# A change to a kernel

A Trainium2 kernel in Tile for eight cores. Each change is traced through the code before it is run; then its result is given, and at the end why.

## The inputs

From the reference program:

~~~python
D_MODEL = 1024
BATCH = 1
SEQ = 1024
DEPTH = 1
CHUNK = 64
D_MIX = D_MODEL
A_WIDTH = 512
A_GROUPS = 4
A_GROUP_DIM = A_WIDTH // A_GROUPS
A_BLOCK = 128
B_HEADS = 8
B_HEAD_DIM = 64
B_WIDTH = B_HEADS * B_HEAD_DIM
B_KV_DIM = B_HEAD_DIM
IDX_HEADS = 8
IDX_DIM = 64
TOPK_MAX = 256
Q_BLOCK = 128
NORM_EPS = 1e-6
NEG = -1e30
IN_SIZES = (A_WIDTH, A_WIDTH, A_WIDTH,
            B_WIDTH, B_KV_DIM, B_KV_DIM, B_WIDTH,
            IDX_HEADS * IDX_DIM, IDX_DIM, IDX_HEADS)
D_IN = 3272
kernel_name = "hybrid_sgu_dsa_chunk_causal_block"
_drawn_inputs = setup_float32
def setup_float32(seed: int = 0) -> dict:
    key = jax.random.key(0)
    ks = jax.random.split(key, 11)
    f32 = jnp.float32
    return {
        "x": jax.random.normal(ks[0], (BATCH, SEQ, D_MODEL), f32),
        "norm_gain": 1.0 + 0.02 * jax.random.normal(ks[1], (DEPTH, D_MODEL), f32),
        "w_in": jax.random.normal(ks[2], (DEPTH, D_MODEL, D_IN), f32) * D_MODEL ** -0.5,
        "sgu_norm_gain": 1.0 + 0.02 * jax.random.normal(ks[3], (DEPTH, A_WIDTH), f32),
        "sgu_w": jax.random.normal(ks[4], (DEPTH, A_GROUPS, A_BLOCK, A_BLOCK), f32) * A_BLOCK ** -0.5,
        "sgu_b": 1.0 + 0.1 * jax.random.normal(ks[5], (DEPTH, A_GROUPS, A_BLOCK), f32),
        "q_norm_gain": 1.0 + 0.02 * jax.random.normal(ks[6], (DEPTH, B_HEAD_DIM), f32),
        "k_norm_gain": 1.0 + 0.02 * jax.random.normal(ks[7], (DEPTH, B_HEAD_DIM), f32),
        "idx_k_norm_gain": 1.0 + 0.02 * jax.random.normal(ks[8], (DEPTH, IDX_DIM), f32),
        "branch_norm_gain": 1.0 + 0.02 * jax.random.normal(ks[9], (DEPTH, D_MIX), f32),
        "w_out": jax.random.normal(ks[10], (DEPTH, D_MIX, D_MODEL), f32) * D_MIX ** -0.5,
    }
def setup_float32(seed=0):
    import zlib
    import numpy as np
    out = dict(_drawn_inputs(seed))
    spreads = {}
    factors = {'sgu_norm_gain': 8.0,
     'sgu_b': 2.994,
     'q_norm_gain': 8.0,
     'k_norm_gain': 8.0,
     'branch_norm_gain': 5.554}
    for name, (base, spread) in spreads.items():
        noise = np.random.default_rng([zlib.crc32(name.encode()), seed]).standard_normal(out[name].shape)
        drawn = base * np.exp(spread * noise) if base else spread * noise
        out[name] = __import__('jax').numpy.asarray(drawn.astype(out[name].dtype))
    for name, factor in factors.items():
        out[name] = (out[name] * factor).astype(out[name].dtype)
    return out
def setup_inputs():
    return {k: jnp.asarray(v).astype(jnp.bfloat16) for k, v in setup_float32(0).items()}
~~~

## The kernel

This version passes the check below.

~~~python
import numpy as np
import ml_dtypes
from statistics import NormalDist
import concourse.bass as bass
from concourse import mybir
from concourse.libnrt import (
    TRN2_NUM_CORES_PER_NODE,
    PhysicalAddress,
    get_dma_mask_from_physical,
    logical_to_physical_core_id,
)
from concourse.kernels.custom_comms.mesh import (
    tile_mesh_allgather_device,
    tile_mesh_alltoall_device,
)
F32 = mybir.dt.float32
F32R = mybir.dt.float32r
BF = mybir.dt.bfloat16
F16 = mybir.dt.float16
ACTF = mybir.ActivationFunctionType
ALU = mybir.AluOpType
AX = mybir.AxisListType
GROUPS = [list(range(8))]
NEG = -1e30
EPS = 1e-6
TOPK = 256
CAPS = [0.5, 0.2, 0.1, 0.05, 0.025]
DAMP = [1.0, 0.8, 0.7, 0.6, 0.5]
AIM = 243.5
def input_shard_spec():
    return {}
def _tables():
    bf = ml_dtypes.bfloat16
    ident = np.eye(128, dtype=np.float32)
    p = np.arange(128)
    em = np.zeros((128, 8, 128), np.float32)
    for b in range(8):
        for q in range(16):
            for h in range(8):
                em[b * 16 + q, b, h * 16 + q] = 1.0
    z = np.zeros((128, 240), np.float32)
    z[p, 112 + p % 16] = 1.0
    cb = np.concatenate([em.reshape(128, 1024), z], 1).astype(bf)
    q1 = (p[:, None] % 16 == p[None, :] % 16).astype(np.float32)
    bm = (p[:, None, None] // 16 == np.arange(8)[None, :, None]).astype(np.float32)
    bm = np.broadcast_to(bm, (128, 8, 8)).reshape(128, 64)
    hm = (p[:, None, None] // 16 == np.arange(8)[None, None, :]).astype(np.float32)
    hm = np.broadcast_to(hm, (128, 8, 8)).reshape(128, 64)
    iota = np.broadcast_to(255.0 - np.arange(24, dtype=np.float32), (128, 24))
    cf = np.concatenate([q1, bm, hm, iota], 1).astype(np.float32)
    corr = np.zeros((8, 128, 128), np.float32)
    adm = np.zeros((8, 128, 1024), np.float32)
    rows = np.zeros((8, 128, 32), np.float32)
    alibi = np.zeros((8, 1, 128), np.float32)
    nd = NormalDist()
    keys = np.arange(1024)
    for c in range(8):
        for i in range(128):
            h, r = i // 16, i % 16
            corr[c, i] = -2.0 * 2.0 ** -(h + 1) * np.maximum(p - (16 * c + r), 0)
            b = i // 16
            tok = 128 * b + 16 * c + r
            n = (tok // 64 + 1) * 64
            adm[c, i] = np.where(keys < n, 0.0, NEG)
            nb = 128.0 * (b + 1)
            if n > TOPK:
                zq = nd.inv_cdf(1 - AIM / n)
                f = nd.pdf(zq)
                kk = 1.0 / (n * f)
                cap = 3e38
            else:
                zq, kk, cap = 0.0, 0.0, -1e29
            rows[c, i, 0] = zq
            rows[c, i, 2] = cap
            rows[c, i, 3] = 512.0 / min(512.0, nb)
            for k, v in enumerate(CAPS):
                kd = DAMP[k] * kk
                rows[c, i, 4 + k] = v + AIM * kd
                rows[c, i, 10 + k] = -v + AIM * kd
                rows[c, i, 16 + k] = AIM * kd
                rows[c, i, 22 + k] = kd
        alibi[c, 0] = 128 * c + p
    pc = np.concatenate([corr, adm], 2).astype(bf)
    return (cb, cf, pc, ident.astype(bf), rows, alibi.astype(np.float16),
            ident.astype(np.float16))
def kernel(tc, ins, outs):
    nc = tc.nc
    x = ins["x"][0]
    w = ins["w_in"][0]
    wo = ins["w_out"][0]
    out = outs[0][0]
    t_cb, t_cf, t_pc, t_id, t_rows, t_alibi, t_id16 = _tables()
    d_cb = nc.inline_tensor(t_cb, name="d_cb")
    d_cf = nc.inline_tensor(t_cf, name="d_cf")
    d_pc = nc.inline_tensor(t_pc, name="d_pc")
    d_id = nc.inline_tensor(t_id, name="d_id")
    d_rows = nc.inline_tensor(t_rows, name="d_rows")
    d_alibi = nc.inline_tensor(t_alibi, name="d_alibi")
    d_id16 = nc.inline_tensor(t_id16, name="d_id16")
    pid = nc.sync.partition_id()
    E = mybir.EngineType
    sb = tc.sbuf_pool(name="sb", bufs=1)
    wk = tc.sbuf_pool(name="wk", bufs=2)
    pp = tc.psum_pool(name="pp", bufs=2)
    order = tc.manual_schedule(engines={E.PE, E.Activation, E.DVE, E.Pool, E.SP})
    with sb as sb, wk as wk, pp as pp, order:
        def S(shape, dt, name):
            tag = {"ma": "vn", "ya": "vg", "sv": "qhl", "GT": "lob", "M": "QI"}.get(name, name)
            return sb.tile(shape, dt, name=name, tag=tag)
        def W(shape, dt, tag, bufs=2):
            return wk.tile(shape, dt, name=tag, tag=tag, bufs=bufs)
        def MM(shape, dt=F32):
            return pp.tile(shape, dt, name="mm", tag="mm", bufs=2)
        def SC(shape, dt=F32):
            return pp.tile(shape, dt, name="sc", tag="sc", bufs=2)
        def powm(out_ap, in_ap, n):
            nc.gpsimd.tensor_tensor(out_ap, in_ap, mh[:, 0:n], ALU.pow)
        def wtile(a, b, name):
            tag = {"w_uv": "big16", "w_iq": "w8a", "w_az": "w8a", "w_q": "w8b"}.get(name, name)
            return sb.tile([128, 8, b - a], BF, name=name, tag=tag)
        def wload(eng, a, b, name, t=None):
            if t is None:
                t = wtile(a, b, name)
            eng.dma_start(out=t[:], in_=w[:, a:b].rearrange("(k p) n -> p k n", p=128))
            return t
        def bload(eng, ap, n, name):
            t = S([128, n], BF, name)
            eng.dma_start(out=t[:], in_=ap.partition_broadcast(128))
            return t
        def core(t):
            return t[bass.ds(pid, 1), :, :].rearrange("o p n -> (o p) n")
        idt = S([128, 128], BF, "idt")
        nc.scalar.dma_start(out=idt[:], in_=d_id[:, :])
        ident = idt[:]
        ng = S([8, 128], BF, "ng")
        nc.scalar.dma_start(out=ng[:], in_=ins["norm_gain"][0].rearrange("(k p) -> k p", p=128))
        xs = S([128, 1024], BF, "xs")
        xv = x.rearrange("(b c r) d -> c b r d", b=8, c=8, r=16)
        nc.sync.dma_start(out=xs[:], in_=xv[bass.ds(pid, 1), :, :, :].rearrange("o b r d -> (o b) r d"))
        xb = S([128, 1024], BF, "xb")
        nc.sync.dma_start(out=xb[:], in_=x[bass.ds(pid * 128, 128), :])
        w_ik = wload(nc.sync, 3200, 3272, "w_ik")
        w_iq = wload(nc.sync, 2688, 3200, "w_iq")
        w_kv = wload(nc.sync, 2048, 2176, "w_kv")
        w_q = wload(nc.sync, 1536, 2048, "w_q")
        fill = S([128, 512], BF, "fill")
        nc.vector.memset(fill[:], 0.0)
        fps = pp.tile([128, 512], F32, name="fps", tag="acc1", bufs=1)
        def warm(n, cols=512):
            for _ in range(n):
                nc.tensor.matmul(fps[:, 0:cols], lhsT=fill[:, 0:128], rhs=fill[:, 0:cols], start=True, stop=True, skip_group_check=True)
        mh = S([128, 8], F32, "mh")
        nc.gpsimd.memset(mh[:], -0.5)
        one1 = S([128, 1], F32, "one1")
        nc.gpsimd.memset(one1[:], 1.0)
        one2 = S([128, 1], F32, "one2")
        nc.gpsimd.tensor_tensor(one2[:], one1[:], mh[:, 0:1], ALU.pow)
        gik = bload(nc.gpsimd, ins["idx_k_norm_gain"][0], 64, "gik")
        gk = bload(nc.gpsimd, ins["k_norm_gain"][0], 64, "gk")
        id16 = S([128, 128], F16, "id16")
        nc.gpsimd.dma_start(out=id16[:], in_=d_id16[:, :])
        gq = bload(nc.gpsimd, ins["q_norm_gain"][0], 64, "gq")
        cf = S([128, 280], F32, "cf")
        nc.gpsimd.dma_start(out=cf[:], in_=d_cf[:, :])
        Q1 = cf[:, 0:128]
        BM = cf[:, 128:192].rearrange("p (a b) -> p a b", a=8)
        HM = cf[:, 192:256].rearrange("p (a b) -> p a b", a=8)
        IO = cf[:, 256:280]
        cb = S([128, 1264], BF, "cb")
        nc.gpsimd.dma_start(out=cb[:], in_=d_cb[:, :])
        EM = cb[:, 0:1024].rearrange("p (b m) -> p b m", b=8)
        Z = cb[:, 1024:1264]
        sendk = S([128, 256], BF, "sendk")
        nc.gpsimd.memset(sendk[64:128, 128:256], 0.0)
        send = S([128, 192], BF, "send")
        nc.gpsimd.memset(send[64:128, 0:128], 0.0)
        QT = S([65, 8, 8, 16], F16, "QT")
        for h in range(8):
            nc.gpsimd.memset(QT[64:65, :, h, :], 2.0 ** -(h + 1))
        mixes = [S([128, 4, 8, 16], BF, "mix%d" % i) for i in range(2)]
        for mx in mixes:
            nc.gpsimd.memset(mx[:], 0.0)
        ones = S([128, 128], F32, "ones")
        nc.gpsimd.memset(ones[:], 1.0 / 128)
        onesr = S([128, 128], F32R, "onesr")
        nc.gpsimd.tensor_copy(onesr[:], ones[:])
        idr = S([128, 128], F32R, "idr")
        nc.gpsimd.tensor_copy(idr[:], ident)
        every = S([128, 8, 1024], BF, "every")
        gkq = S([128, 64], F32, "gkq")
        nc.gpsimd.tensor_tensor(gkq[:], gk[:], gq[:], ALU.mult)
        nc.gpsimd.memset(every[:].bitcast(F32), 0.0)
        nc.sync.dma_start(out=send[64:65, 0:128].bitcast(F16), in_=core(d_alibi))
        rowc = S([128, 32], F32, "rowc")
        nc.sync.dma_start(out=rowc[:], in_=core(d_rows))
        pc = S([128, 1152], BF, "pc")
        nc.sync.dma_start(out=pc[:], in_=core(d_pc))
        corr = pc[:, 0:128]
        admt = pc[:, 128:1152]
        warm(9)
        g8p = pp.tile([128, 8], BF, name="g8p", tag="acc0", bufs=1)
        nc.tensor.transpose(g8p[:], ng[:], idt[0:8, 0:8])
        g8 = S([128, 8], F32, "g8")
        nc.vector.tensor_copy(g8[:], g8p[:])
        junk = S([128, 1024], BF, "junk")
        def transposes(xt):
            ps = MM([128, 8, 128], BF)
            for k in range(8):
                nc.tensor.transpose(ps[:, k, :], xt[:, k * 128:(k + 1) * 128], ident)
            return ps
        def msq(xt, nm):
            ms = S([128, 1], F32, "ms" + nm)
            nc.scalar.activation(junk[:], xt[:], ACTF.Square, scale=1.0 / 32.0, accum_out=ms[:])
            return ms
        def e2of(ms, nm):
            e2 = S([128, 1], F32, "e2" + nm)
            nc.vector.tensor_scalar(e2[:], ms[:], EPS, EPS, ALU.add, ALU.mult)
            return e2
        def rstdof(ms, nm):
            mse = S([128, 1], F32, "mse" + nm)
            nc.gpsimd.tensor_scalar(mse[:], ms[:], EPS, 1.0, ALU.add, ALU.mult)
            rstd = S([128, 1], F32, "rstd" + nm)
            powm(rstd[:], mse[:], 1)
            return rstd
        his = S([128, 8, 128], BF, "his")
        los = S([128, 8, 128], BF, "los")
        hib = S([128, 8, 128], BF, "hib")
        lob = S([128, 8, 128], BF, "lob")
        pts = transposes(xs)
        mss = msq(xs, "s")
        prs = []
        for hf in range(2):
            hs = slice(4 * hf, 4 * hf + 4)
            pr = W([128, 4, 128], F32, "prod")
            nc.vector.tensor_tensor(pr[:], pts[:, hs, :], g8[:, hs].unsqueeze(2).to_broadcast([128, 4, 128]), ALU.mult)
            nc.scalar.copy(his[:, hs, :], pr[:])
            prs.append(pr)
        ptb = transposes(xb)
        for hf in range(2):
            hs = slice(4 * hf, 4 * hf + 4)
            nc.vector.tensor_tensor(los[:, hs, :], prs[hf][:], his[:, hs, :], ALU.subtract)
        prs = []
        for hf in range(2):
            hs = slice(4 * hf, 4 * hf + 4)
            pr = W([128, 4, 128], F32, "prod")
            nc.vector.tensor_tensor(pr[:], ptb[:, hs, :], g8[:, hs].unsqueeze(2).to_broadcast([128, 4, 128]), ALU.mult)
            nc.scalar.copy(hib[:, hs, :], pr[:])
            prs.append(pr)
        msb = msq(xb, "b")
        for hf in range(2):
            hs = slice(4 * hf, 4 * hf + 4)
            nc.vector.tensor_tensor(lob[:, hs, :], prs[hf][:], hib[:, hs, :], ALU.subtract)
        e2s = e2of(mss, "s")
        e2b = e2of(msb, "b")
        def proj(ps, srcs, wt, a, b, first=True, last=True):
            n = 8 * len(srcs)
            i = 0
            for t in srcs:
                for k in range(8):
                    nc.tensor.matmul(ps, lhsT=t[:, k, :], rhs=wt[:, k, a:b], start=(first and i == 0), stop=(last and i == n - 1))
                    i += 1
        warm(9)
        piw = pp.tile([128, 8], F32, name="piw", tag="acc0", bufs=1)
        proj(piw[:], [his, los], w_ik, 64, 72)
        wi = S([128, 8], F32, "wi")
        nc.vector.tensor_copy(wi[:], piw[:])
        wd = S([128, 8, 8], F32, "wd")
        nc.vector.tensor_tensor(wd[:], BM, wi[:].unsqueeze(1).to_broadcast([128, 8, 8]), ALU.mult)
        scq = SC([128, 1024])
        piq = scq[:, 0:512]
        proj(piq, [his], w_iq, 0, 512, last=False)
        sck = SC([128, 1024])
        pik = sck[:, 0:64]
        proj(pik, [hib, lob], w_ik, 0, 64)
        st6 = S([128, nc.vector.BN_STATS_DIM], F32, "st6")
        nc.vector.bn_stats(st6[:], pik)
        mv = S([128, nc.vector.BN_AGGR_DIM], F32, "mv")
        nc.vector.bn_aggr(mv[:], st6[:])
        vr = S([128, 1], F32, "vr")
        nc.vector.tensor_scalar(vr[:], mv[:, 1:2], e2b[:], None, ALU.add)
        rski = S([128, 1], F32, "rski")
        powm(rski[:], vr[:], 1)
        kig = S([128, 64], F32, "kig")
        nc.vector.scalar_tensor_tensor(kig[:], pik, mv[:, 0:1], gik[:], ALU.subtract, ALU.mult)
        pw = pp.tile([128, 8, 8], F32, name="pw", tag="acc0", bufs=1)
        nc.tensor.matmul(pw[:].rearrange("p a b -> p (a b)"), lhsT=Q1, rhs=wd[:].rearrange("p a b -> p (a b)"), start=True, stop=True)
        wm = S([128, 8, 8], F32, "wm")
        nc.vector.tensor_tensor(wm[:], pw[:], HM, ALU.mult)
        wq = S([128, 8], F32, "wq")
        nc.vector.tensor_reduce(wq[:], wm[:], AX.X, ALU.add)
        wsg_ = S([128, 8], F32, "wsgn")
        nc.scalar.activation(wsg_[:], wq[:], ACTF.Sign)
        kih = S([128, 2, 64], BF, "kih")
        nc.vector.tensor_scalar(kih[:], kig[:].unsqueeze(1).to_broadcast([128, 2, 64]), rski[:], None, ALU.mult)
        kil = S([128, 64], BF, "kil")
        nc.vector.scalar_tensor_tensor(kil[:], kig[:], rski[:], kih[:, 0, :], ALU.mult, ALU.subtract)
        proj(piq, [los], w_iq, 0, 512, first=False)
        pkt = pp.tile([128, 2, 128], BF, name="pkt", tag="acc0", bufs=1)
        nc.tensor.transpose(pkt[:, 0, :], kih[:].rearrange("p a d -> p (a d)"), ident)
        nc.tensor.transpose(pkt[0:64, 1, :], kil[:], ident)
        nc.vector.tensor_copy(sendk[:, 0:128], pkt[:, 0, :])
        nc.vector.tensor_copy(sendk[0:64, 128:256], pkt[0:64, 1, :])
        GK = S([128, 8, 256], BF, "GK")
        tile_mesh_allgather_device(tc, GK[:], sendk[:], "R p f -> S p R f", replica_groups=GROUPS, stream="gk")
        rstdb = rstdof(msb, "b")
        rstds = rstdof(mss, "s")
        wab = S([128, 8], F32, "wab")
        nc.vector.tensor_tensor(wab[:], wq[:], wsg_[:], ALU.mult)
        ES = S([128, 8, 128], F32R, "ES")
        def es(b):
            nc.gpsimd.tensor_scalar(ES[:, b, :], Z[:, 112 - 16 * b:240 - 16 * b], wsg_[:, b:b + 1], None, ALU.mult)
        es(0)
        pkv = sck[:, 512:640]
        proj(pkv, [hib, lob], w_kv, 0, 128)
        qhl = S([128, 8, 2, 64], BF, "qhl")
        piq3 = piq.rearrange("p (h d) -> p h d", h=8)
        nc.scalar.copy(qhl[:, :, 0, :], piq3)
        nc.vector.tensor_tensor(qhl[:, :, 1, :], piq3, qhl[:, :, 0, :], ALU.subtract)
        ssk = S([128, 1], F32, "ssk")
        nc.scalar.activation(junk[:, 0:64], pkv[:, 0:64], ACTF.Square, scale=0.125, accum_out=ssk[:])
        QI = S([128, 8, 8, 16], BF, "QI")
        for hf in range(2):
            pqt = MM([128, 4, 128], BF)
            for h in range(4):
                nc.tensor.transpose(pqt[:, h, :], qhl[:, 4 * hf + h, :, :].rearrange("p a d -> p (a d)"), ident)
            ev = nc.vector.tensor_copy if hf else nc.scalar.copy
            ev(QI[:, :, 4 * hf:4 * hf + 4, :], pqt[:].rearrange("p h (b q) -> p b h q", b=8))
        nc.scalar.activation(send[:, 128:192], pkv[:, 64:128], ACTF.Copy, scale=rstdb[:])
        vk = S([128, 1], F32, "vk")
        nc.vector.tensor_scalar(vk[:], ssk[:], e2b[:], None, ALU.add)
        rsk = S([128, 1], F32, "rsk")
        powm(rsk[:], vk[:], 1)
        pq = MM([128, 512])
        proj(pq[:], [his], w_q, 0, 512, last=False)
        k16 = S([128, 64], F16, "k16")
        nc.vector.scalar_tensor_tensor(k16[:], pkv[:, 0:64], rsk[:], gkq[:], ALU.mult, ALU.mult)
        pkT = MM([64, 128], F16)
        nc.tensor.transpose(pkT[:], k16[:], id16[:])
        nc.vector.tensor_copy(send[0:64, 0:128].bitcast(F16), pkT[:])
        G = S([128, 8, 192], BF, "G")
        tile_mesh_allgather_device(tc, G[:], send[:], "R p f -> S p R f", replica_groups=GROUPS, stream="kv")
        w_uv = wtile(0, 1024, "w_uv")
        w_o = S([128, 8, 1024], BF, "w_o")
        nc.gpsimd.tensor_copy(w_uv[0:1, 0, 0:1], send[0:1, 0:1])
        for b in range(1, 8):
            es(b)
        gbr = S([128, 1024], BF, "gbr")
        gsg = S([128, 512], BF, "gsg")
        wsg = S([128, 4, 128], BF, "wsg")
        bsg4 = S([4, 128], BF, "bsg4")
        wload(nc.sync, 0, 1024, "w_uv", w_uv)
        nc.sync.dma_start(out=wsg[:], in_=ins["sgu_w"][0].rearrange("g i j -> i g j"))
        nc.sync.dma_start(out=bsg4[:], in_=ins["sgu_b"][0])
        nc.sync.dma_start(out=gsg[:], in_=ins["sgu_norm_gain"][0].partition_broadcast(128))
        w_az = wload(nc.sync, 1024, 1536, "w_az")
        nc.sync.dma_start(out=gbr[:], in_=ins["branch_norm_gain"][0].partition_broadcast(128))
        units = [(b, 0, min(512, 128 * b + 128)) for b in range(8)] + [(b, 512, 128 * b - 384) for b in range(4, 8)]
        acc = [pp.tile([128, 512], F32, name="acc%d" % i, tag="acc%d" % i, bufs=1) for i in range(2)]
        pend = []
        def combine(b, c0, cw, R):
            nc.tensor.matmul(acc[c0 // 512][:, 0:cw], lhsT=ES[:, b, :], rhs=R[:, 0:cw],
                             start=(b == 0 and c0 == 0) or (b == 4 and c0 == 512), stop=(b == 7), skip_group_check=True)
        s = S([128, 1024], F32, "s")
        def stats():
            st = S([128, nc.vector.BN_STATS_DIM], F32, "sst")
            nc.vector.bn_stats(st[:], acc[0][:])
            sa = S([128, nc.vector.BN_AGGR_DIM], F32, "ssa")
            nc.vector.bn_aggr(sa[:], st[:])
            mu = S([128, 1], F32, "mu")
            nc.vector.tensor_tensor(mu[:], sa[:, 0:1], rowc[:, 3:4], ALU.mult)
            e2 = S([128, 1], F32, "se2")
            nc.vector.scalar_tensor_tensor(e2[:], sa[:, 0:1], sa[:, 0:1], sa[:, 1:2], ALU.mult, ALU.add)
            m2 = S([128, 1], F32, "m2")
            nc.vector.tensor_tensor(m2[:], mu[:], mu[:], ALU.mult)
            va = S([128, 1], F32, "va")
            nc.vector.scalar_tensor_tensor(va[:], e2[:], rowc[:, 3:4], m2[:], ALU.mult, ALU.subtract)
            va2 = S([128, 1], F32, "va2")
            nc.gpsimd.tensor_scalar(va2[:], va[:], 1e-30, 0.0, ALU.max, ALU.add)
            rs = S([128, 1], F32, "rs")
            powm(rs[:], va2[:], 1)
            return mu, rs
        lg = None
        for i, (b, c0, cw) in enumerate(units):
            lg = SC([128, 512]) if i % 3 else MM([128, 512])
            lgv = lg[:, 0:cw]
            R = W([128, 512], F32R, "R", bufs=5)
            j0, j1 = c0 // 128, (c0 + cw) // 128
            qb = QI[:, b, :, :].rearrange("p h q -> p (h q)")
            nc.tensor.matmul(lgv, lhsT=qb, rhs=GK[:, j0:j1, 0:128], start=True, stop=False)
            nc.tensor.matmul(lgv, lhsT=qb[0:64, :], rhs=GK[0:64, j0:j1, 128:256], start=False, stop=True)
            if i % 2 == 0 or i == 11:
                nc.scalar.activation(R[:, 0:cw], lgv, ACTF.Relu, scale=wab[:, b:b + 1])
            else:
                nc.vector.tensor_scalar(R[:, 0:cw], lgv, 0.0, wab[:, b:b + 1], ALU.max, ALU.mult)
            pend.append((b, c0, cw, R))
            if len(pend) > 2:
                combine(*pend.pop(0))
            if i == 10:
                mu, rs = stats()
                nc.vector.tensor_tensor(s[:, 0:512], acc[0][:], admt[:, 0:512], ALU.add)
        while pend:
            combine(*pend.pop(0))
        VV = S([128, 8, 2, 64], BF, "VV")
        nc.gpsimd.tensor_copy(VV[:], G[:, :, 128:192].unsqueeze(2).to_broadcast([128, 8, 2, 64]))
        nc.scalar.preload_act_table_set("gelu_apprx_tanh_and_others")
        pv = SC([128, 4, 128])
        proj(pv[:].rearrange("p g c -> p (g c)"), [hib], w_uv, 512, 1024)
        pb4 = MM([128, 4], BF)
        nc.tensor.transpose(pb4[:], bsg4[:], ident[0:4, 0:4])
        bsg = S([128, 4], F32, "bsg")
        nc.scalar.copy(bsg[:], pb4[:])
        pws = MM([128, 4, 128], BF)
        for g in range(4):
            nc.tensor.transpose(pws[:, g, :], wsg[:, g, :], ident)
        WT = S([128, 4, 128], BF, "WT")
        nc.scalar.copy(WT[:], pws[:])
        nc.gpsimd.memset(WT[64:128, :, 0:64], 0.0)
        vg = S([128, 4, 128], F32, "vg")
        vs = S([128, 8], F32, "vs")
        for g in range(4):
            nc.scalar.activation(vg[:, g, :], pv[:, g, :], ACTF.Gelu_apprx_tanh, scale=rstdb[:], accum_out=vs[:, g:g + 1])
        proj(pq[:], [los], w_q, 0, 512, first=False)
        for g in range(4):
            nc.scalar.activation(junk[:, 0:128], vg[:, g, :], ACTF.Square, accum_out=vs[:, 4 + g:5 + g])
        sq = W([128, 8, 64], F32, "sq", 1)
        pq3 = pq[:].rearrange("p (h d) -> p h d", h=8)
        nc.scalar.activation(sq[:], pq3, ACTF.Square, scale=0.125)
        pu = SC([128, 512])
        proj(pu[:], [hib], w_uv, 0, 512)
        w_bz = wload(nc.sync, 2176, 2688, "w_bz")
        nc.sync.dma_start(out=w_o[:], in_=wo.rearrange("(k p) n -> p k n", p=128))
        ug = S([128, 512], F32, "ug")
        nc.scalar.activation(ug[:], pu[:], ACTF.Gelu_apprx_tanh, scale=rstdb[:])
        vs2 = S([128, 8], F32, "vs2")
        nc.gpsimd.tensor_scalar(vs2[:], vs[:], 1.0 / 128, 0.0, ALU.mult, ALU.add)
        vmm = S([128, 4], F32, "vmm")
        nc.gpsimd.tensor_tensor(vmm[:], vs2[:, 0:4], vs2[:, 0:4], ALU.mult)
        vvv = S([128, 4], F32, "vvv")
        nc.gpsimd.tensor_tensor(vvv[:], vs2[:, 4:8], vmm[:], ALU.subtract)
        vve = S([128, 4], F32, "vve")
        nc.gpsimd.tensor_scalar(vve[:], vvv[:], 0.0, EPS, ALU.max, ALU.add)
        vrs = S([128, 4], F32, "vrs")
        powm(vrs[:], vve[:], 4)
        vmr = S([128, 4], F32, "vmr")
        nc.gpsimd.tensor_tensor(vmr[:], vs2[:, 0:4], vrs[:], ALU.mult)
        vmn = S([128, 4], F32, "vmn")
        nc.gpsimd.tensor_scalar(vmn[:], vmr[:], -1.0, 0.0, ALU.mult, ALU.add)
        pza = SC([128, 512])
        proj(pza[:], [hib], w_az, 0, 512)
        nc.vector.tensor_tensor(s[:, 512:1024], acc[1][:], admt[:, 512:1024], ALU.add)
        s16 = S([128, 1024], F16, "s16")
        nit = len(CAPS)
        th = S([128, 8], F32, "th")
        nc.vector.scalar_tensor_tensor(th[:, 0:1], mu[:], rs[:], rowc[:, 0:1], ALU.mult, ALU.add)
        nc.vector.tensor_scalar(s16[:], s[:], rs[:], -60000.0, ALU.mult, ALU.max)
        thm = S([128, 8], F32, "thm")
        cnt = S([128, 8], F32, "cnt")
        stp = S([128, 8], F32, "stp")
        GE = S([128, 1024], BF, "GE")
        ssq = S([128, 8], F32, "ssq")
        vq = S([128, 8], F32, "vq")
        rsq = S([128, 8], F32, "rsq")
        q16 = S([128, 8, 64], F16, "q16")
        for i in range(nit + 1):
            cur = th[:, i:i + 1]
            nc.vector.tensor_scalar(GE[:], s16[:], cur, None, ALU.is_ge, ALU.add, accum_out=cnt[:, i:i + 1])
            if i == nit:
                break
            nc.vector.tensor_scalar(thm[:, i:i + 1], cur, rowc[:, 16 + i:17 + i], None, ALU.subtract)
            nc.vector.tensor_scalar(stp[:, i:i + 1], cnt[:, i:i + 1], rowc[:, 22 + i:23 + i], rowc[:, 4 + i:5 + i], ALU.mult, ALU.min)
            nc.vector.scalar_tensor_tensor(th[:, i + 1:i + 2], stp[:, i:i + 1], rowc[:, 10 + i:11 + i], thm[:, i:i + 1], ALU.max, ALU.add)
            if i == 3:
                nc.vector.tensor_reduce(ssq[:], sq[:], AX.X, ALU.add)
                nc.vector.tensor_scalar(vq[:], ssq[:], e2s[:], 64.0, ALU.add, ALU.mult)
                powm(rsq[:], vq[:], 8)
        nc.vector.tensor_tensor(q16[:], pq3, rsq[:].unsqueeze(2).to_broadcast([128, 8, 64]), ALU.mult)
        pzb = SC([128, 512])
        proj(pzb[:], [his], w_bz, 0, 512)
        pQT = MM([64, 8, 128], F16)
        for h in range(8):
            nc.tensor.transpose(pQT[:, h, :], q16[:, h, :], id16[:])
        vn = S([128, 4, 128], F32, "vn")
        vb = S([128, 4, 128], BF, "vb")
        sv = S([128, 4, 128], F32, "sv")
        ya = S([128, 4, 128], F32, "ya")
        ssy = S([128, 4], F32, "ssy")
        sye = S([128, 4], F32, "sye")
        yrs = S([128, 4], F32, "yrs")
        ma = S([128, 4, 128], F32, "ma")
        mab = S([128, 4, 128], BF, "mab")
        sza = S([128, 512], F32, "sza")
        szb = S([128, 512], F32, "szb")
        zga = S([128, 512], F32, "zga")
        zgb = S([128, 512], BF, "zgb")
        def fl(t, hf):
            return t[:, 2 * hf:2 * hf + 2, :].rearrange("p g c -> p (g c)")
        def a_vn(hf):
            for g in (2 * hf, 2 * hf + 1):
                nc.scalar.activation(vn[:, g, :], vg[:, g, :], ACTF.Identity, scale=vrs[:, g:g + 1], bias=vmn[:, g:g + 1])
            nc.gpsimd.tensor_tensor(fl(vb, hf), fl(vn, hf), gsg[:, 256 * hf:256 * hf + 256], ALU.mult)
        def a_sg(hf):
            psg = MM([128, 2, 128])
            for k in range(2):
                nc.tensor.matmul(psg[:, k, :], lhsT=WT[:, 2 * hf + k, :], rhs=vb[:, 2 * hf + k, :], start=True, stop=True)
            for k in range(2):
                g = 2 * hf + k
                nc.scalar.activation(sv[:, g, :], psg[:, k, :], ACTF.Identity, bias=bsg[:, g:g + 1])
            nc.gpsimd.tensor_tensor(fl(ya, hf), ug[:, 256 * hf:256 * hf + 256], fl(sv, hf), ALU.mult)
        def a_rms(hf):
            gs = slice(2 * hf, 2 * hf + 2)
            for g in (2 * hf, 2 * hf + 1):
                nc.scalar.activation(junk[:, 0:128], ya[:, g, :], ACTF.Square, scale=128.0 ** -0.5, accum_out=ssy[:, g:g + 1])
            nc.gpsimd.tensor_tensor(fl(ma, hf), fl(ya, hf), zga[:, 256 * hf:256 * hf + 256], ALU.mult)
            nc.gpsimd.tensor_scalar(sye[:, gs], ssy[:, gs], EPS, 1.0, ALU.add, ALU.mult)
            powm(yrs[:, gs], sye[:, gs], 2)
        def a_mab(hf):
            gs = slice(2 * hf, 2 * hf + 2)
            nc.gpsimd.tensor_tensor(mab[:, gs, :], ma[:, gs, :], yrs[:, gs].unsqueeze(2).to_broadcast([128, 2, 128]), ALU.mult)
        den = S([128, 8], F32, "den")
        d2 = S([128, 8], F32R, "d2")
        nmx = S([128, 8], F32, "nmx")
        ob = S([128, 1024], BF, "ob")
        chunk = {0: 0, 1: 0, 2: 2, 3: 2, 4: 4, 5: 4, 6: 4, 7: 4}
        M = S([128, 1024], BF, "M")
        obank = {}
        tiles = {}
        def filler(ps, nf, cols=512):
            for _ in range(nf):
                nc.tensor.matmul(ps[:, 0:cols], lhsT=fill[:, 0:128], rhs=fill[:, 0:cols], start=True, stop=True, skip_group_check=True)
        def scores(b, ps, msk):
            n = 128 * (b + 1)
            qb = QT[:, b, :, :].rearrange("p h q -> p (h q)")
            for c0 in range(0, n, 512):
                cw = min(512, n - c0)
                j0, j1 = c0 // 128, (c0 + cw) // 128
                nc.tensor.matmul(ps[:, c0:c0 + cw], lhsT=qb, rhs=G[0:65, j0:j1, 0:128].bitcast(F16), start=True, stop=False, skip_group_check=True)
                if c0 + cw == n:
                    nc.tensor.matmul(ps[:, n - 128:n], lhsT=ident, rhs=corr, start=False, stop=False, skip_group_check=True)
                nc.tensor.matmul(ps[:, c0:c0 + cw], lhsT=EM[:, b, :], rhs=msk[:, c0:c0 + cw], start=False, stop=True, skip_group_check=True)
            tiles[b] = ps
        def soft(b):
            n = 128 * (b + 1)
            ps = tiles[b]
            nc.vector.tensor_reduce(nmx[:, b:b + 1], ps[:, 0:n], AX.X, ALU.max, negate=True)
            P = W([128, 1024], BF, "P", bufs=3)
            nc.scalar.activation(P[:, 0:n], ps[:, 0:n], ACTF.Exp, bias=nmx[:, b:b + 1], accum_out=den[:, b:b + 1])
            tiles[b] = P
        def turn(b, evac):
            P = tiles[b]
            pT = MM([128, 8, 128], BF)
            for j in range(b + 1):
                nc.tensor.transpose(pT[:, j, :], P[:, 128 * j:128 * j + 128], ident)
            PT = W([128, 8, 128], BF, "PT", bufs=3)
            evac(PT[:, 0:b + 1, :], pT[:, 0:b + 1, :])
            tiles[b] = PT
        def values(b):
            PT = tiles[b]
            c = chunk[b]
            if c not in obank:
                obank[c] = pp.tile([128, 4, 128], F32, name="o%d" % c, tag="acc%d" % (c == 4), bufs=1)
            o = obank[c][:, b - c, :]
            for j in range(b + 1):
                nc.tensor.matmul(o, lhsT=VV[:, j, :, :].rearrange("p a d -> p (a d)"), rhs=PT[:, j, :], start=(j == 0), stop=(j == b), skip_group_check=True)
        norms = {}
        def norm_a(b0, nb):
            bs = slice(b0, b0 + nb)
            o = obank[b0][:, 0:nb, :]
            nc.vector.scalar_tensor_tensor(d2[:, bs], den[:, bs], EPS * 128, den[:, bs], ALU.mult, ALU.mult)
            osq = W([128, 4, 128], F32R, "osq")
            nc.scalar.activation(osq[:, 0:nb, :], o, ACTF.Square)
            og = W([128, 4, 4, 16], F32, "og")
            ov = o.rearrange("p b (h e q) -> p h e b q", e=2, q=16)
            for e in range(2):
                r = slice(64 * e, 64 * e + 64)
                nc.vector.tensor_tensor(og[r, :, 0:nb, :], ov[r, :, e, :, :], GT[r, :, bs, :], ALU.mult)
            norms[b0] = (osq, og)
        def norm_b(b0, nb, mix):
            bs = slice(b0, b0 + nb)
            osq, og = norms[b0]
            pn = MM([128, 4, 128])
            nc.tensor.matmul(pn[:, 0:nb, :], lhsT=onesr[:], rhs=osq[:, 0:nb, :], start=True, stop=False, skip_group_check=True)
            for k in range(nb):
                b = b0 + k
                nc.tensor.matmul(pn[:, k, :], lhsT=d2[:, b:b + 1].to_broadcast([128, 128]), rhs=idr[:], start=False, stop=(k == nb - 1), skip_group_check=True)
            lnr = W([128, 4, 128], F32, "lnr")
            nc.scalar.activation(lnr[:, 0:nb, :], pn[:, 0:nb, :], ACTF.Ln)
            rT = W([128, 4, 128], F32, "rT")
            nc.scalar.activation(rT[:, 0:nb, :], lnr[:, 0:nb, :], ACTF.Exp, scale=-0.5)
            rv = rT[:, 0:nb, :].rearrange("p b (h e q) -> p h e b q", e=2, q=16)
            for e in range(2):
                r = slice(64 * e, 64 * e + 64)
                nc.vector.tensor_tensor(mix[r, :, bs, :], og[r, :, 0:nb, :], rv[r, :, e, :, :], ALU.mult)
        def base(i):
            nc.tensor.matmul(po[i][:], lhsT=ident, rhs=xs[:, 512 * i:512 * i + 512], start=True, stop=False, skip_group_check=True)
            for g in range(4):
                nc.tensor.matmul(po[i][:], lhsT=maL[:, g, :, :].rearrange("p r q -> p (r q)"), rhs=w_o[:, g, 512 * i:512 * i + 512], start=False, stop=False, skip_group_check=True)
        def project(mix):
            for i in range(2):
                for g in range(4):
                    nc.tensor.matmul(po[i][:], lhsT=mix[:, g, :, :].rearrange("p b q -> p (b q)"), rhs=w_o[:, 4 + g, 512 * i:512 * i + 512], start=False, stop=(g == 3), skip_group_check=True)
        def emit(b0, nb):
            rows = slice(16 * b0, 16 * (b0 + nb))
            nc.vector.tensor_copy(ob[rows, 0:512], po[0][rows, :])
            nc.scalar.copy(ob[rows, 512:1024], po[1][rows, :])
        ovw = out.rearrange("(b c r) d -> b r c d", b=8, c=8, r=16)
        def store(b, eng):
            eng.dma_start(out=ovw[b], in_=every[16 * b:16 * b + 16, :, :])
        V, A = nc.vector.tensor_copy, nc.scalar.copy
        a_vn(0)
        a_vn(1)
        nc.scalar.activation(sza[:], pza[:], ACTF.Silu, scale=rstdb[:])
        nc.scalar.activation(szb[:], pzb[:], ACTF.Silu, scale=rstds[:])
        nc.gpsimd.tensor_tensor(zga[:], sza[:], gbr[:, 0:512], ALU.mult)
        nc.gpsimd.tensor_tensor(zgb[:], szb[:], gbr[:, 512:1024], ALU.mult)
        for hf in range(2):
            nc.scalar.copy(QT[0:64, :, 4 * hf:4 * hf + 4, :], pQT[:, 4 * hf:4 * hf + 4, :].rearrange("p h (b q) -> p b h q", b=8))
        nc.scalar.preload_act_table_set("natural_log_exp_and_others")
        fp2 = pp.tile([128, 512], F32, name="fp2", tag="acc0", bufs=1)
        filler(fp2, 7)
        s01 = pp.tile([128, 512], F32, name="s01", tag="acc1", bufs=1)
        scores(0, s01[:, 0:128], admt)
        scores(1, s01[:, 128:384], admt)
        a_sg(0)
        a_sg(1)
        filler(fp2, 3)
        s2 = S([128, 1024], F32, "s2")
        nc.vector.scalar_tensor_tensor(s2[:], GE[:], NEG, s[:], ALU.mult, ALU.add)
        cand = S([128, 64], F32, "cand")
        s2v = s2[:].rearrange("p (k e) -> p e k", e=8)
        for e in range(8):
            nc.vector.max(cand[:, 8 * e:8 * e + 8], s2v[:, e, :])
        v24 = S([128, 24], F32, "v24")
        for k in range(3):
            nc.vector.max(v24[:, 8 * k:8 * k + 8], cand[:])
            if k < 2:
                nxt = S([128, 64], F32, "cand%d" % k)
                nc.vector.match_replace(nxt[:], v24[:, 8 * k:8 * k + 8], cand[:], NEG)
                cand = nxt
                nc.vector.tensor_reduce(nmx[:, k:k + 1], tiles[k], AX.X, ALU.max, negate=True)
        for b in (0, 1):
            n = 128 * (b + 1)
            P = W([128, 1024], BF, "P", bufs=3)
            nc.scalar.activation(P[:, 0:n], tiles[b], ACTF.Exp, bias=nmx[:, b:b + 1], accum_out=den[:, b:b + 1])
            tiles[b] = P
        cc = S([128, 1], F32, "cc")
        nc.vector.tensor_scalar(cc[:], cnt[:, nit:nit + 1], 232.0, 255.0, ALU.max, ALU.min)
        j24 = S([128, 24], F32, "j24")
        tf = S([128, 1], F32, "tf")
        nc.vector.scalar_tensor_tensor(j24[:], IO, cc[:], v24[:], ALU.is_equal, ALU.mult, accum_out=tf[:])
        tf2 = S([128, 1], F32, "tf2")
        nc.vector.tensor_tensor(tf2[:], tf[:], rowc[:, 2:3], ALU.min)
        nc.vector.tensor_scalar(M[:], s[:], tf2[:], NEG, ALU.is_lt, ALU.mult)
        pgz = MM([128, 4, 128], BF)
        for g in range(4):
            nc.tensor.transpose(pgz[:, g, :], zgb[:, g * 128:(g + 1) * 128], ident)
        GT = S([128, 4, 8, 16], F32, "GT")
        nc.scalar.copy(GT[:].rearrange("p h b q -> p h (b q)"), pgz[:])
        filler(fp2, 2)
        pT = MM([128, 8, 128], BF)
        nc.tensor.transpose(pT[:, 0, :], tiles[0][:, 0:128], ident)
        for j in range(2):
            nc.tensor.transpose(pT[:, 1 + j, :], tiles[1][:, 128 * j:128 * j + 128], ident)
        PT = W([128, 8, 128], BF, "PT", bufs=3)
        nc.scalar.copy(PT[:, 0:3, :], pT[:, 0:3, :])
        tiles[0] = PT
        tiles[1] = PT[:, 1:3, :]
        a_rms(0)
        a_rms(1)
        a_mab(0)
        a_mab(1)
        fp3 = SC([128, 512])
        filler(fp3, 1)
        scores(7, SC([128, 1024]), M)
        soft(7)
        scores(6, SC([128, 1024]), M)
        values(0)
        values(1)
        pma = MM([128, 4, 128], BF)
        for g in range(4):
            nc.tensor.transpose(pma[:, g, :], mab[:, g, :], ident)
        maT = S([128, 8, 64], BF, "maT")
        nc.scalar.copy(maT[:].rearrange("p s (g q) -> p s g q", g=4), pma[:].rearrange("p g (s q) -> p s g q", s=8))
        maG = S([128, 8, 64], BF, "maG")
        tile_mesh_alltoall_device(tc, maG[:], maT[:], replica_groups=GROUPS)
        maL = S([128, 4, 8, 16], BF, "maL")
        nc.gpsimd.tensor_copy(maL[:], maG[:].rearrange("p r (g q) -> p g r q", g=4))
        soft(6)
        turn(7, V)
        scores(5, SC([128, 1024]), M)
        soft(5)
        values(7)
        norm_a(0, 2)
        turn(6, V)
        scores(4, SC([128, 1024]), M)
        soft(4)
        values(6)
        norm_b(0, 2, mixes[0])
        turn(5, V)
        scores(3, SC([128, 1024]), M)
        soft(3)
        values(5)
        turn(4, V)
        scores(2, MM([128, 512]), M)
        soft(2)
        values(4)
        norm_a(4, 4)
        po = [SC([128, 512])]
        base(0)
        turn(3, V)
        norm_b(4, 4, mixes[0])
        values(3)
        turn(2, V)
        values(2)
        norm_a(2, 2)
        po.append(SC([128, 512]))
        base(1)
        norm_b(2, 2, mixes[1])
        project(mixes[0])
        emit(4, 4)
        emit(0, 2)
        project(mixes[1])
        emit(2, 2)
        parts = [slice(64, 128), slice(0, 32), slice(32, 64)]
        with tc.collective(replica_groups=GROUPS, shared_outs=[every[:]], sems=3, stream="out") as cc:
            for arm in tc.SwitchCoreId([E.Pool], n=2 * TRN2_NUM_CORES_PER_NODE):
                rank = arm.logical % 8
                first = arm.logical - rank
                phys = [logical_to_physical_core_id(first + r, arm.node_id_4, trn_type="TRN2") for r in range(8)]
                masks = [get_dma_mask_from_physical(p, phys[0]) for p in phys]
                dst = PhysicalAddress.from_phys(phys[0], node_id=arm.node_id_4)
                for k, rows in enumerate(parts):
                    cc.remote_dma(every[rows, rank, :], ob[rows, :], remote_sem=cc.sems[k],
                                  pid=dst.pnc, routing_id=dst.rid, dma_engine_mask=masks[rank])
                if rank == 0:
                    for k, rows in enumerate(parts):
                        cc.wait_inc(cc.sems[k], sum(bin(m).count("1") for m in masks), acquire=[every[rows, :, :]])
        for b in (4, 5, 6, 7, 0, 1):
            store(b, nc.sync)
        store(2, nc.sync)
        store(3, nc.scalar)
~~~

## The check

Each version is built for the chip and then run in the instruction-level simulator with its race detector on. The run must end, and the outputs must be finite and agree with the reference within bounds. A version can fail by a data race, a semaphore race, a deadlock, NaN or inf, wrong values, a read of memory that it has not written, or a refusal by the build. The simulator fills memory that was never written with NaN and refuses most reads of bytes that still belong to an earlier tile. Tile gives a tile its slot at its first write; tiles of one tag take their slots in the order in which the code first writes them, while other ready work may be reordered; a deadlock over slots is found when the kernel is built.

## Change 1, to the kernel above

~~~diff
--- before.py
+++ after.py
@@ -506,16 +506,16 @@
                 g = 2 * hf + k
                 nc.scalar.activation(sv[:, g, :], psg[:, k, :], ACTF.Identity, bias=bsg[:, g:g + 1])
             nc.gpsimd.tensor_tensor(fl(ya, hf), ug[:, 256 * hf:256 * hf + 256], fl(sv, hf), ALU.mult)
-        def a_rms(hf):
-            gs = slice(2 * hf, 2 * hf + 2)
-            for g in (2 * hf, 2 * hf + 1):
+        def a_rms():
+            for g in range(4):
                 nc.scalar.activation(junk[:, 0:128], ya[:, g, :], ACTF.Square, scale=128.0 ** -0.5, accum_out=ssy[:, g:g + 1])
-            nc.gpsimd.tensor_tensor(fl(ma, hf), fl(ya, hf), zga[:, 256 * hf:256 * hf + 256], ALU.mult)
-            nc.gpsimd.tensor_scalar(sye[:, gs], ssy[:, gs], EPS, 1.0, ALU.add, ALU.mult)
-            powm(yrs[:, gs], sye[:, gs], 2)
-        def a_mab(hf):
-            gs = slice(2 * hf, 2 * hf + 2)
-            nc.gpsimd.tensor_tensor(mab[:, gs, :], ma[:, gs, :], yrs[:, gs].unsqueeze(2).to_broadcast([128, 2, 128]), ALU.mult)
+            for hf in range(2):
+                nc.gpsimd.tensor_tensor(fl(ma, hf), fl(ya, hf), zga[:, 256 * hf:256 * hf + 256], ALU.mult)
+            nc.gpsimd.tensor_scalar(sye[:], ssy[:], EPS, 1.0, ALU.add, ALU.mult)
+            powm(yrs[:], sye[:], 4)
+            for hf in range(2):
+                gs = slice(2 * hf, 2 * hf + 2)
+                nc.gpsimd.tensor_tensor(mab[:, gs, :], ma[:, gs, :], yrs[:, gs].unsqueeze(2).to_broadcast([128, 2, 128]), ALU.mult)
         den = S([128, 8], F32, "den")
         d2 = S([128, 8], F32R, "d2")
         nmx = S([128, 8], F32, "nmx")
@@ -538,20 +538,22 @@
                     nc.tensor.matmul(ps[:, n - 128:n], lhsT=ident, rhs=corr, start=False, stop=False, skip_group_check=True)
                 nc.tensor.matmul(ps[:, c0:c0 + cw], lhsT=EM[:, b, :], rhs=msk[:, c0:c0 + cw], start=False, stop=True, skip_group_check=True)
             tiles[b] = ps
-        def soft(b):
+        def red(b):
+            nc.vector.tensor_reduce(nmx[:, b:b + 1], tiles[b][:, 0:128 * (b + 1)], AX.X, ALU.max, negate=True)
+        def ex(b):
             n = 128 * (b + 1)
-            ps = tiles[b]
-            nc.vector.tensor_reduce(nmx[:, b:b + 1], ps[:, 0:n], AX.X, ALU.max, negate=True)
-            P = W([128, 1024], BF, "P", bufs=3)
-            nc.scalar.activation(P[:, 0:n], ps[:, 0:n], ACTF.Exp, bias=nmx[:, b:b + 1], accum_out=den[:, b:b + 1])
+            P = W([128, 1024], BF, "P", bufs=4)
+            nc.scalar.activation(P[:, 0:n], tiles[b][:, 0:n], ACTF.Exp, bias=nmx[:, b:b + 1], accum_out=den[:, b:b + 1])
             tiles[b] = P
-        def turn(b, evac):
+        def turn(b):
             P = tiles[b]
             pT = MM([128, 8, 128], BF)
             for j in range(b + 1):
                 nc.tensor.transpose(pT[:, j, :], P[:, 128 * j:128 * j + 128], ident)
+            tiles[b] = pT
+        def evac(b, f):
             PT = W([128, 8, 128], BF, "PT", bufs=3)
-            evac(PT[:, 0:b + 1, :], pT[:, 0:b + 1, :])
+            f(PT[:, 0:b + 1, :], tiles[b][:, 0:b + 1, :])
             tiles[b] = PT
         def values(b):
             PT = tiles[b]
@@ -562,34 +564,38 @@
             for j in range(b + 1):
                 nc.tensor.matmul(o, lhsT=VV[:, j, :, :].rearrange("p a d -> p (a d)"), rhs=PT[:, j, :], start=(j == 0), stop=(j == b), skip_group_check=True)
         norms = {}
-        def norm_a(b0, nb):
+        def n_sq(b0, nb):
+            osq = W([128, 4, 128], F32R, "osq")
+            nc.scalar.activation(osq[:, 0:nb, :], obank[b0][:, 0:nb, :], ACTF.Square)
+            norms[b0] = [osq]
+        def n_og(b0, nb):
             bs = slice(b0, b0 + nb)
-            o = obank[b0][:, 0:nb, :]
             nc.vector.scalar_tensor_tensor(d2[:, bs], den[:, bs], EPS * 128, den[:, bs], ALU.mult, ALU.mult)
-            osq = W([128, 4, 128], F32R, "osq")
-            nc.scalar.activation(osq[:, 0:nb, :], o, ACTF.Square)
             og = W([128, 4, 4, 16], F32, "og")
-            ov = o.rearrange("p b (h e q) -> p h e b q", e=2, q=16)
+            ov = obank[b0][:, 0:nb, :].rearrange("p b (h e q) -> p h e b q", e=2, q=16)
             for e in range(2):
                 r = slice(64 * e, 64 * e + 64)
                 nc.vector.tensor_tensor(og[r, :, 0:nb, :], ov[r, :, e, :, :], GT[r, :, bs, :], ALU.mult)
-            norms[b0] = (osq, og)
-        def norm_b(b0, nb, mix):
-            bs = slice(b0, b0 + nb)
-            osq, og = norms[b0]
+            norms[b0].append(og)
+        def n_pe(b0, nb):
             pn = MM([128, 4, 128])
-            nc.tensor.matmul(pn[:, 0:nb, :], lhsT=onesr[:], rhs=osq[:, 0:nb, :], start=True, stop=False, skip_group_check=True)
+            nc.tensor.matmul(pn[:, 0:nb, :], lhsT=onesr[:], rhs=norms[b0][0][:, 0:nb, :], start=True, stop=False, skip_group_check=True)
             for k in range(nb):
                 b = b0 + k
                 nc.tensor.matmul(pn[:, k, :], lhsT=d2[:, b:b + 1].to_broadcast([128, 128]), rhs=idr[:], start=False, stop=(k == nb - 1), skip_group_check=True)
+            norms[b0].append(pn)
+        def n_act(b0, nb):
             lnr = W([128, 4, 128], F32, "lnr")
-            nc.scalar.activation(lnr[:, 0:nb, :], pn[:, 0:nb, :], ACTF.Ln)
+            nc.scalar.activation(lnr[:, 0:nb, :], norms[b0][2][:, 0:nb, :], ACTF.Ln)
             rT = W([128, 4, 128], F32, "rT")
             nc.scalar.activation(rT[:, 0:nb, :], lnr[:, 0:nb, :], ACTF.Exp, scale=-0.5)
-            rv = rT[:, 0:nb, :].rearrange("p b (h e q) -> p h e b q", e=2, q=16)
+            norms[b0].append(rT)
+        def n_mix(b0, nb, mix):
+            bs = slice(b0, b0 + nb)
+            rv = norms[b0][3][:, 0:nb, :].rearrange("p b (h e q) -> p h e b q", e=2, q=16)
             for e in range(2):
                 r = slice(64 * e, 64 * e + 64)
-                nc.vector.tensor_tensor(mix[r, :, bs, :], og[r, :, 0:nb, :], rv[r, :, e, :, :], ALU.mult)
+                nc.vector.tensor_tensor(mix[r, :, bs, :], norms[b0][1][r, :, 0:nb, :], rv[r, :, e, :, :], ALU.mult)
         def base(i):
             nc.tensor.matmul(po[i][:], lhsT=ident, rhs=xs[:, 512 * i:512 * i + 512], start=True, stop=False, skip_group_check=True)
             for g in range(4):
@@ -598,8 +604,7 @@
             for i in range(2):
                 for g in range(4):
                     nc.tensor.matmul(po[i][:], lhsT=mix[:, g, :, :].rearrange("p b q -> p (b q)"), rhs=w_o[:, 4 + g, 512 * i:512 * i + 512], start=False, stop=(g == 3), skip_group_check=True)
-        def emit(b0, nb):
-            rows = slice(16 * b0, 16 * (b0 + nb))
+        def emit(rows):
             nc.vector.tensor_copy(ob[rows, 0:512], po[0][rows, :])
             nc.scalar.copy(ob[rows, 512:1024], po[1][rows, :])
         ovw = out.rearrange("(b c r) d -> b r c d", b=8, c=8, r=16)
@@ -639,7 +644,7 @@
                 nc.vector.tensor_reduce(nmx[:, k:k + 1], tiles[k], AX.X, ALU.max, negate=True)
         for b in (0, 1):
             n = 128 * (b + 1)
-            P = W([128, 1024], BF, "P", bufs=3)
+            P = W([128, 1024], BF, "P", bufs=4)
             nc.scalar.activation(P[:, 0:n], tiles[b], ACTF.Exp, bias=nmx[:, b:b + 1], accum_out=den[:, b:b + 1])
             tiles[b] = P
         cc = S([128, 1], F32, "cc")
@@ -653,28 +658,33 @@
         pgz = MM([128, 4, 128], BF)
         for g in range(4):
             nc.tensor.transpose(pgz[:, g, :], zgb[:, g * 128:(g + 1) * 128], ident)
-        GT = S([128, 4, 8, 16], F32, "GT")
-        nc.scalar.copy(GT[:].rearrange("p h b q -> p h (b q)"), pgz[:])
         filler(fp2, 2)
         pT = MM([128, 8, 128], BF)
         nc.tensor.transpose(pT[:, 0, :], tiles[0][:, 0:128], ident)
         for j in range(2):
             nc.tensor.transpose(pT[:, 1 + j, :], tiles[1][:, 128 * j:128 * j + 128], ident)
+        a_rms()
         PT = W([128, 8, 128], BF, "PT", bufs=3)
         nc.scalar.copy(PT[:, 0:3, :], pT[:, 0:3, :])
         tiles[0] = PT
         tiles[1] = PT[:, 1:3, :]
-        a_rms(0)
-        a_rms(1)
-        a_mab(0)
-        a_mab(1)
+        GT = S([128, 4, 8, 16], F32, "GT")
+        nc.scalar.copy(GT[:].rearrange("p h b q -> p h (b q)"), pgz[:])
         fp3 = SC([128, 512])
         filler(fp3, 1)
         scores(7, SC([128, 1024]), M)
-        soft(7)
         scores(6, SC([128, 1024]), M)
+        red(7)
+        red(6)
         values(0)
         values(1)
+        ex(7)
+        ex(6)
+        n_sq(0, 2)
+        n_og(0, 2)
+        filler(MM([128, 512]), 3)
+        turn(7)
+        evac(7, V)
         pma = MM([128, 4, 128], BF)
         for g in range(4):
             nc.tensor.transpose(pma[:, g, :], mab[:, g, :], ident)
@@ -684,42 +694,55 @@
         tile_mesh_alltoall_device(tc, maG[:], maT[:], replica_groups=GROUPS)
         maL = S([128, 4, 8, 16], BF, "maL")
         nc.gpsimd.tensor_copy(maL[:], maG[:].rearrange("p r (g q) -> p g r q", g=4))
-        soft(6)
-        turn(7, V)
         scores(5, SC([128, 1024]), M)
-        soft(5)
+        scores(4, SC([128, 1024]), M)
+        red(5)
+        red(4)
+        turn(6)
+        evac(6, V)
         values(7)
-        norm_a(0, 2)
-        turn(6, V)
-        scores(4, SC([128, 1024]), M)
-        soft(4)
+        ex(5)
+        ex(4)
+        scores(3, SC([128, 1024]), M)
         values(6)
-        norm_b(0, 2, mixes[0])
-        turn(5, V)
-        scores(3, SC([128, 1024]), M)
-        soft(3)
+        n_pe(0, 2)
+        red(3)
+        scores(2, SC([128, 512]), M)
+        red(2)
+        turn(5)
+        evac(5, V)
+        ex(3)
+        n_act(0, 2)
+        turn(4)
+        evac(4, V)
+        n_mix(0, 2, mixes[0])
+        ex(2)
         values(5)
-        turn(4, V)
-        scores(2, MM([128, 512]), M)
-        soft(2)
         values(4)
-        norm_a(4, 4)
+        n_sq(4, 4)
+        turn(3)
+        evac(3, V)
+        turn(2)
+        evac(2, V)
+        n_og(4, 4)
         po = [SC([128, 512])]
         base(0)
-        turn(3, V)
-        norm_b(4, 4, mixes[0])
         values(3)
-        turn(2, V)
         values(2)
-        norm_a(2, 2)
+        n_pe(4, 4)
+        n_sq(2, 2)
+        n_act(4, 4)
+        n_og(2, 2)
+        n_mix(4, 4, mixes[0])
+        n_pe(2, 2)
+        n_act(2, 2)
         po.append(SC([128, 512]))
         base(1)
-        norm_b(2, 2, mixes[1])
         project(mixes[0])
-        emit(4, 4)
-        emit(0, 2)
+        n_mix(2, 2, mixes[1])
+        emit(slice(0, 128))
         project(mixes[1])
-        emit(2, 2)
+        emit(slice(32, 64))
         parts = [slice(64, 128), slice(0, 32), slice(32, 64)]
         with tc.collective(replica_groups=GROUPS, shared_outs=[every[:]], sems=3, stream="out") as cc:
             for arm in tc.SwitchCoreId([E.Pool], n=2 * TRN2_NUM_CORES_PER_NODE):
~~~

### Trace

1. Hunks in the diff's order.
 - `a_rms`/`a_mab` fuse into one `a_rms()`: `ssy`, `sye`, `yrs`, `ma`, `mab`, now four columns at once.
 - `soft` splits into `red` and `ex`; tag `P` goes from 3 to 4 buffers.
 - `turn` splits into `turn` and `evac`; the PSUM tile is held in `tiles[b]`.
 - `norm_a`/`norm_b` split into `n_sq`, `n_og`, `n_pe`, `n_act`, `n_mix` through the list `norms[b0]`.
 - `emit` takes a row slice.
 - The early `P` for b=0,1 also gets `bufs=4`.
 - The `GT` copy moves behind `a_rms()` and the `PT` copy.
 - The tail is reordered, with a new `filler(MM([128, 512]), 3)`; `scores(2)` moves from tag `mm` to `sc`; the first `emit` covers rows 0:128.

2. Fused `a_rms()`. ACT squares four groups of `ya`, then Pool runs `ma` twice, `sye[:]`, `powm(yrs[:], sye[:], 4)` (reads `mh[:, 0:4]`, and `mh` is 8 wide), then `mab` twice. All operands are SBUF, so Pool may touch them. `ya` comes from `a_sg`, whose ACT and Pool parts stand earlier on the same queues. `ma` shares tag `vn`; the last reader of `vn` is the `vb` product, earlier on Pool. Every column of `ssy` is written before `sye[:]` reads it.

3. Space: does the fourth `P` buffer fit? It adds 2048 bytes per partition. Tags of `sb`, in bytes:
 - Weights: 1152 + 8192 + 2048 + 8192 + 16384 + 16384 + 8192 = 60544.
 - `idt`, `ng`, `xs`, `xb`, `fill`: 5632. Gains and `id16`: 640. `cf`, `cb`: 3648. `sendk`, `send`: 896.
 - `QT`, two mixes, `ones`, `onesr`, `idr`: 5632. `every`: 16384. `gkq`, `rowc`, `pc`: 2688. `junk`, `his`, `los`, `hib`, `lob`: 10240.
 - Shared `vn`, `vg`, `qhl`, `QI`: 8192. `wd`, `kig`, `wm`, `kih`, `kil`, `k16`: 1280. `GK`, `ES`, `G`: 11264. `gbr`, `gsg`, `wsg`, `bsg4`: 4352.
 - `s`, `VV`, `WT`, `ug`, `s16`, `GE`: 13312. `q16`, `vb`, `mab`: 3072. `sza`, `szb`, `zga`, `zgb`: 7168. `ob`, `s2`, three `cand`, `v24`, `j24`: 7104. `maT`, `maG`, `maL`: 3072. About 56 tiles of 32: 1792.
 
 That is 166912. Tags of `wk`: `prod` 4096, `R` 10240, `sq` 2048, `P` 8192, `PT` 6144, `osq` 4096, `og` 2048, `lnr` 4096, `rT` 4096, or 45056. Together 211968 against 208 KiB = 212992, which the Trainium skill's SBUF page gives as about the usable size. It fits by about 900 bytes; anything the mesh helpers allocate is not printed.

4. Tag `sc`, two slots of two banks. Order: `fp3` s0, 7 s1, 6 s0, 5 s1, 4 s0, 3 s1, 2 s0, `po[0]` s1, `po[1]` s0. `scores(5)` waits for `red(7)` and `ex(7)`, both issued earlier in code, needing only `scores(7)`. `scores(4)` waits for `ex(6)`; `scores(3)` for `ex(5)`, written just above it; `scores(2)` for `ex(4)`; `po[0]` for `ex(3)`; `po[1]` for `ex(2)`. Each releasing instruction precedes its waiter in code, so the queue orders form no cycle here. `scores(2)` uses 384 of 512 columns.

5. Tag `mm`, two slots. Order: `pgz` s0, `pT`(0,1) s1, filler s0, `pT7` s1, `pma` s0, `pT6` s1, `pn0` s0, `pT5` s1, `pT4` s0, `pT3` s1, `pT2` s0, `pn4` s1, `pn2` s0. Does the moved `GT` copy block the new filler? The filler needs `pgz` or `pT`(0,1) read; ACT reaches `GT` after `a_rms` and the `PT` copy, none of which waits on later PE work. `pT6` needs `evac(7, V)` or the `maT` copy, both above it. `pn0` needs the `maT` copy or `evac(6, V)`, both above it. `pT4` needs `n_act(0, 2)` or `evac(5, V)`, both above it: ACT does `ex(5)`, `ex(4)`, `ex(3)`, then `Ln`; `scores(3)` and `n_pe(0, 2)` lie before `turn(4)` on PE. `pT2` needs `evac(4, V)`; `pn4` needs `evac(3, V)`; `pn2` needs `evac(2, V)`. Closed by code order at every reuse.

6. Tags `P` and `PT`. `P` order 0,1,7,6 then 5,4,3,2: 5 and 4 reuse 0 and 1, transposed long before; 3 reuses 7 after `turn(7)`; 2 reuses 6 after `turn(6)`. `PT`, three slots: (0,1), 7, 6, 5, 4, 3, 2. Tile 5 needs `values(1)`, 4 needs `values(7)`, 3 needs `values(6)`, 2 needs `values(5)`; each stands earlier on PE than the matching evacuation.

7. The `norms` list: index 0 `osq`, 1 `og`, 2 `pn`, 3 `rT`. For b0=0, 4 and 2 the calls come as `n_sq`, `n_og`, `n_pe`, `n_act`, `n_mix`, so every index names the intended tile. The third `osq` needs `n_pe(0, 2)`; the third `og` and `rT` need `n_mix(0, 2)`; all precede. `d2` is written in `n_og` before `n_pe`. `GT` is written before `n_og(0, 2)`.

8. The accumulator banks. `o0` and later `o2` share acc0: `values(3)` waits for `n_sq(0, 2)` and `n_og(0, 2)`, both earlier. `o4` in acc1 follows `s01`. The PSUM page of the Trainium skill says `first_mm` clears bits but not data across the bank; the chains of `values(7)`, `(6)`, `(5)`, `(4)` each finish before the next opens on PE, so no partial sum is lost.

9. `emit(slice(0, 128))`. Are rows 32:64 wrong or undefined? `mixes[0]` was memset to zero, so those rows of `po` hold a finite base. `project(mixes[1])` then adds without `start`, bits still set, and `emit(slice(32, 64))` overwrites those `ob` rows. The rewrite is on the same engine per column half, and Tile orders the PE writes after the mid-group reads. The remote copies of rows 32:64 come after both. `mixes[1]` is zero elsewhere, so the other rows are already final at the first emit.

10. Weighing: new operands are PSUM reads by VectorE or ScalarE and SBUF work on Pool, all permitted. The riskiest new accesses are the fourth `P` buffer, closed by 211968 against about 208 KiB, and `turn(4)` taking `pn0`'s bank, closed by `n_act(0, 2)` preceding it. No fault was met; the forecast is a pass, with the thin space margin the main doubt.

Verdict before the run: it passes the check (chance of passing: 87 in 100).

### Result

The version passed the check.

## Why change 1 passed

A near version deadlocked:

~~~text
concourse.bass_interp.DeadlockException: Deadlock detected!
Tile og_979 (needed by I-980, InstTensorTensor from kernel.py::578) is waiting for a slot of tag 'og' (without tag= or offset=, a tile's tag is its name) of pool 'wk' (bufs=2); all of that tag's slots are held by og_804, og_949.
Tile rT_992 (needed by I-993, InstActivation from kernel.py::591) is waiting for a slot of tag 'rT' (without tag= or offset=, a tile's tag is its name) of pool 'wk' (bufs=2); all of that tag's slots are held by rT_910, rT_976.
If the tiles on a line above must be live at the same time, raise bufs= for their tag or give some of them another tag.
[cut]
~~~

From that version to this one:

~~~diff
--- before.py
+++ after.py
@@ -716,4 +716,5 @@
         turn(4)
         evac(4, V)
+        n_mix(0, 2, mixes[0])
         ex(2)
         values(5)
@@ -733,5 +734,4 @@
         n_act(4, 4)
         n_og(2, 2)
-        n_mix(0, 2, mixes[0])
         n_mix(4, 4, mixes[0])
         n_pe(2, 2)
~~~

The riskiest place is the two-slot tags `og` and `rT` in the split norm code. Three groups use them: b0=0, b0=4, b0=2, so the third tile of each tag takes the slot of b0=0. The last reader of both b0=0 tiles is `n_mix(0, 2, mixes[0])`, on the Vector queue. In this version that call stands right after `evac(4, V)`, ahead of `n_og(4, 4)`, `n_og(2, 2)` and `n_act(2, 2)`, so the slots are free when the third tiles are first written.

The near version placed the call after `n_og(2, 2)`. The message shows `og_979`, needed by a TensorTensor, waiting while `og_804` and `og_949` hold the tag: the write in `n_og(2, 2)` precedes, on the same manually ordered queue, the `n_mix` that would free the b0=0 tile (`og_804`, the lower-numbered of the two holders). `rT_992` waiting on `rT_910` and `rT_976` follows likewise: its release is the same `n_mix`, stuck behind that write. The two hunks that differ move only this line. The rule, from the message and the `manual_schedule` line with `bufs=2`: on the same manually ordered queue, a slot's releasing read must not stand behind the write that needs the slot.

On a chip. No chip run of this version is shown, and a pass in the simulator leaves that open.

The trace in hindsight. The forecast was right. Step 7 decided it, with "The third `osq` needs `n_pe(0, 2)`; the third `og` and `rT` need `n_mix(0, 2)`; all precede"; it names exactly the line the near version moved. Step 10 ranks other places as riskiest, the `P` buffer and `turn(4)`, though the near run shows the `n_mix` position is the fragile one.

Step 5's order of the `mm` tiles is the code's, and the labels s0 and s1 are only names. Step 1 is false in "now four columns at once" for three of its five tiles: only `sye` and `yrs` are computed so, while `ssy` is still filled one group at a time and `ma` and `mab` in two halves, as step 2 says. The verdict does not rest on that.

Step 3 left the mesh helpers' space open; the pass settles that the build fits.

To carry over. When one helper is split into per-engine pieces under a manual order, check for each tag that the last read of the tile whose slot is reused stands before the first write of the new tile on the same queue, or, on another queue, does not stand behind work that waits for that write.
